# A change to a kernel

A Trainium2 kernel in raw Bass. Each change is traced through the code before it is run; then its result is given, and at the end why.

## The inputs

From the reference program:

~~~python
D_MODEL = 1024
BATCH = 1
SEQ = 512
DEPTH = 2
DEC_BATCH = 8
DEC_SEQ = 8
PAST_LEN = 2048
PAGE_SIZE = 128
HEAD_DIM = 64
N_HEADS = D_MODEL // HEAD_DIM
H_A = N_HEADS // 2
KVH_A = 2
G_A = H_A // KVH_A
H_B = N_HEADS - H_A
CMP_LEN = 32
CMP_STRIDE = 16
CMP_HIDDEN = 2 * HEAD_DIM
SEL_LEN = 64
SEL_TOP = 16
WIN_A = 512
DIL_CONFIGS = ((128, 1), (512, 4), (2048, 16))
WIN_B = 2048
D_FF = 4 * D_MODEL
BLOCK = 128
RMS_EPS = 1e-6
NEG = -1e30
FORCE = 1e9
SCALE = HEAD_DIM ** -0.5
SPLITS = (H_A * HEAD_DIM, 2 * KVH_A * HEAD_DIM, 2 * KVH_A * HEAD_DIM, 2 * KVH_A * HEAD_DIM,
          3 * H_A, H_B * HEAD_DIM, 2 * H_B * HEAD_DIM)
D_IN = sum(SPLITS)
kernel_name = 'nsa_dilated_hybrid_decode'
_drawn_inputs = setup_inputs
def setup_inputs(seed: int = 0) -> dict:
    key = jax.random.key(seed)
    ks = jax.random.split(key, 20)
    n_pages = PAST_LEN // PAGE_SIZE
    n_used = DEC_BATCH * n_pages
    n_pool = -(-(n_used * 5) // 4)
    nrm = jax.random.normal
    f32 = jnp.float32
    page_table = jax.random.permutation(ks[0], n_pool)[:n_used].reshape(DEC_BATCH, n_pages).astype(jnp.int32)
    return {
        'x_prompt': nrm(ks[1], (BATCH, SEQ, D_MODEL), f32),
        'x_sample': nrm(ks[2], (DEC_BATCH, DEC_SEQ, D_MODEL), f32),
        'cache_kv_cmp': nrm(ks[3], (DEPTH, n_pool, PAGE_SIZE, 2, KVH_A, HEAD_DIM), f32),
        'cache_kv_sel': nrm(ks[4], (DEPTH, n_pool, PAGE_SIZE, 2, KVH_A, HEAD_DIM), f32),
        'state_kv_win': nrm(ks[5], (DEPTH, DEC_BATCH, min(WIN_A, PAST_LEN), 2, KVH_A, HEAD_DIM), f32),
        'state_kv_dil': nrm(ks[6], (DEPTH, DEC_BATCH, min(WIN_B, PAST_LEN), 2, H_B, HEAD_DIM), f32),
        'page_table': page_table,
        'norm_attn': 1.0 + 0.02 * nrm(ks[7], (DEPTH, D_MODEL), f32),
        'w_in': nrm(ks[8], (DEPTH, D_MODEL, D_IN), f32) * D_MODEL ** -0.5,
        'cmp_pe': 0.1 * nrm(ks[9], (DEPTH, 2, CMP_LEN, HEAD_DIM), f32),
        'cmp_w1': nrm(ks[10], (DEPTH, 2, CMP_LEN, HEAD_DIM, CMP_HIDDEN), f32) * (CMP_LEN * HEAD_DIM) ** -0.5,
        'cmp_w2': nrm(ks[11], (DEPTH, 2, CMP_HIDDEN, HEAD_DIM), f32) * CMP_HIDDEN ** -0.5,
        'w_out': nrm(ks[12], (DEPTH, D_MODEL, D_MODEL), f32) * D_MODEL ** -0.5,
        'norm_mlp': 1.0 + 0.02 * nrm(ks[13], (DEPTH, D_MODEL), f32),
        'w_up': nrm(ks[14], (DEPTH, D_MODEL, D_FF), f32) * D_MODEL ** -0.5,
        'w_down': nrm(ks[15], (DEPTH, D_FF, D_MODEL), f32) * D_FF ** -0.5,
        'norm_final': 1.0 + 0.02 * nrm(ks[16], (D_MODEL,), f32),
    }
def setup_inputs(seed=0):
    import zlib
    import numpy as np
    out = dict(_drawn_inputs(seed))
    spreads = {}
    factors = {}
    for name, (base, spread) in spreads.items():
        noise = np.random.default_rng([zlib.crc32(name.encode()), seed]).standard_normal(out[name].shape)
        drawn = base * np.exp(spread * noise) if base else spread * noise
        out[name] = __import__('jax').numpy.asarray(drawn.astype(out[name].dtype))
    for name, factor in factors.items():
        out[name] = (out[name] * factor).astype(out[name].dtype)
    return out
~~~

## The kernel

This version passes the check below. Parts that the changes do not touch are left out, as marked.

~~~python
from contextlib import ExitStack
import concourse.bass as bass
import numpy as np
from concourse import mybir
F32 = mybir.dt.float32
I32 = mybir.dt.int32
ALU = mybir.AluOpType
ACT = mybir.ActivationFunctionType
X = mybir.AxisListType.X
ds = bass.ds
P = 128
D = 1024
KT = D // P
DEPTH = 2
SEQ = 512
# ... lines 16 to 22 left out
NT = 5
# ... lines 24 to 38 left out
NZT = 5 * NT
# ... lines 40 to 46 left out
NU = len(UNITS)
U_UP, U_END = 4, NU
WS, SS = 4, 3
STEPS_A, STEPS_D = 8, 4
STEPS, ROUNDS = STEPS_A + STEPS_D, 4
AHEAD, TO_T, TO_PV = 4, 3, 4
STEPS_L = ROUNDS * STEPS
# ... lines 54 to 62 left out
def step_keys(m):
    return (m % 4 + 1) * P
# ... lines 65 to 130 left out
        self.sem, self.per, self.unit = ctx.enter_context(nc.semaphore(name)), per, unit
    def at(self, i, k):
        return i * (self.per * self.unit) + (k * self.unit + 1)
def build(nc, i, o):
    ctx = ExitStack()
    with ctx:
# ... lines 137 to 143 left out
        packed, at = sb("constants", *shape_constants()["constants"].shape), 0
# ... lines 145 to 168 left out
        stat = sb("stat", P, 64)
        sm = sb("sm", P, 64)
# ... lines 171 to 175 left out
        zone = sb("zone", P, 21900)
# ... lines 177 to 188 left out
        W = 11328
        p_bias, p_biasd, p_biasc = part(W, 2, SEQ), part(W + 1024, 2, SEQ), part(W + 7680, 4, 2, 32)
        p_sb = part(W + 2048, 4, 2, SEQ)
# ... lines 192 to 238 left out
        x_tr, x_put, x_h = ev("rows_transposed", 2 * NT), ev("rows_kept", 2 * NT), ev("rows_gained", 2 * NT)
        sq, sq_pair, sq_add = ev("squares", 8), ev("squares_paired", 2), ev("squares_added", 3)
        n_sum, n_eps, n_pow = ev("norm_sums", 1), ev("norm_means", 1), ev("norm_powers", 1)
        n_rec, n_diag, n_scale = ev("norm_inverses", 1), ev("norm_diagonals", 1), ev("norm_scales", 2)
# ... lines 243 to 246 left out
        z_te = ev("z_transposed_kept", NZT)
        z_v = ev("z_values_kept", 3 * NT)
        g_exp = ev("gates_exp", NT)
        g_rdy = ev("gates_ready", 3)
# ... lines 251 to 256 left out
        sg_mm, sg_rdy = ev("sample_gates_product", 1), ev("sample_gates", 3)
        raw_p = load_sem("prompt_chunks_loaded", 4)
        raw_ld = load_sem("raw_loaded", NPG)
        cleared = ev("cleared", 0)
        pb_rdy = ev("compress_bias", 2)
        ct_p, xt_p = ev("prompt_chunks_transposed", 8), ev("prompt_chunks_kept", 8)
        hid_p, hexp_p, hdone_p = ev("prompt_hidden", 2), ev("prompt_hidden_exp", 2), ev("prompt_hidden_done", 2)
        kvc_p, kvc_pk = ev("prompt_compressed", 2), ev("prompt_compressed_kept", 2)
        a_s, a_sb, a_e = ev("scores", STEPS_L), ev("scores_biased", 2 * STEPS_L), ev("probs", 2 * STEPS_L)
        a_w, a_n = ev("row_weights", STEPS_L), ev("probs_weighted", 2 * STEPS_L)
        a_t, a_o = ev("probs_transposed", 2 * STEPS_L), ev("outputs", STEPS_L)
        a_pt = ev("first_head_kept", STEPS_L), ev("second_head_kept", STEPS_L)
        c_s, c_b, c_e, c_w, c_n, c_t, c_k = (ev("chunk_" + n, ROUNDS) for n in (
            "scores", "scores_biased", "probs", "row_weights", "probs_weighted", "probs_transposed", "probsT_kept"))
        a_bias = ev("head_bias", 8)
        a_q, a_g = ev("pair_copies", 12), ev("pair_gates", ROUNDS)
        s_q, s_clear = ev("batch_queries", 1), ev("query_strips_cleared", 1)
# ... lines 274 to 276 left out
        vd_ld = load_sem("dilated_v_loaded", 1)
        td_full, td_used = ev("bank01_full", TD_N), ev("bank01_used", 3)
        sc_full, sc_used = ev("small_banks_full", SC_N), ev("small_banks_used", SC_N)
        h_full, s_hexp, h_done = ev("hidden_full", 2), ev("hidden_exp", 2), ev("hidden_done", 2)
        s_exp = ev("sample_probs", 4)
        s_max = ev("sample_max", 2)
        s_bm = ev("selection_bias", 1)
        s_mask = ev("selection_mask", 1)
        s_gs = ev("group_sums_scaled", 1)
        s_least, s_pad = ev("half_max", 1), ev("selected_padded", 1)
        d_scaled, o_scaled = ev("dilated_out_scaled", 1), ev("sparse_out_scaled", 2)
        oa_full, od_full = ev("sparse_out", 1), ev("dilated_out", 1)
        pts_act, ptk_act = ev("selected_probs_kept", 1), ev("window_dilated_probs_kept", 2)
        out_put = ev("sample_out_kept", 1)
        win_pv = ev("window_out", 1)
        kda_used = ev("dilated_ka_used", 1)
        ch_h = ev("vector_order_hidden", 4)
        ch_l, ch_a, ch_s = ev("vector_order_layer", CH_L), ev("vector_order_prompt", CH_A), ev("vector_order_batch", CH_S)
        s_comb = ev("weights_combined", 4 * NU)
        ma_full, mb_full, mc_full = ev("bank_a_full", 2 * NU), ev("bank_b_full", 3 * NU), ev("bank_c_full", 2 * NU)
        m1_kept, m_taken = ev("m1_kept", NU), ev("unit_banks_taken", 6 * NU)
        x_add, acc_add, r_mul = ev("residual_added", 12 + 32), ev("blocks_added", 24), ev("blocks_scaled", 32)
        th_rdy, td_rdy = ev("h_combined", 20), ev("u_combined", 16)
        u_relu, u_sq = ev("u_relu", 16), ev("u_squared", 16)
        tail = ev("last_weights_used", 1)
        y_tr, y_kept = ev("final_transposed", 2 * NT), [ev(f"final_kept{n}", NT) for n in range(2)]
        fin_out = [load_sem(f"final_stored{n}", 1) for n in range(2)]
        win_out = load_sem("window_state_stored", 0)
        waits_taken_sp, waits_taken_act, waits_taken_pool, waits_taken_pe, waits_taken_dve = (
            ctx.enter_context(nc.semaphore(f"waits_taken_{e}")) for e in ("sp", "act", "pool", "pe", "dve"))
        by_engine = {
# ... lines 308 to 317 stand in the diff
        def begin(eng, name):
            for c in by_engine[name]:
                eng.sem_inc(c.sem, 1)
        block = ctx.enter_context(nc.Block())
        def z_kind(n):
            return Z_CHUNKS[n // NT][0], n % NT
        def in_round(g, m):
            return (g + 1, m - STEPS) if m >= STEPS else (g, m)
        @block.sync
        def _(sp):
            begin(sp, "sync")
            for n in FIRST:
                sp.dma_start(const[n][:], i[n]).then_inc(first_ld.sem, 16)
            for t in range(4):
                sp.dma_start(x_rows[:, t, :], i["x_prompt"][0, t * P:(t + 1) * P, :]).then_inc(x_ld[t].sem, 16)
                if t == 0:
                    sp.dma_start(gains[:].rearrange("p n k -> p (n k)"), i["gains"]).then_inc(gain_ld.sem, 16)
            sp.dma_start(x_rows[0:64, 4, :], i["x_sample"].rearrange("b t d -> (b t) d")).then_inc(x_ld[4].sem, 16)
            with sp.Fori(0, DEPTH) as l:
                L = ds(l, 1)
                def chunk(n, src):
                    if n == 0:
                        sp.wait_ge(tail.sem, tail.at(l, 0))
                    elif n == 1:
                        sp.wait_ge(mc_full.sem, mc_full.at(l, 0))
                    else:
                        sp.wait_ge(z_mm.sem, z_mm.at(l, NT * (n - 1)))
                    width = src.shape[-1]
                    dst = ring[:, n % 2, :].rearrange("p (k c) -> p k c", k=KT)[:, :, 0:width]
                    sp.dma_start(dst, src).then_inc(w_ld[n % 2].sem, 16)
                    copy_state(n)
# ... lines 349 to 412 left out
                sp.wait_ge(z_v.sem, z_v.at(l, 3 * NT))
# ... lines 414 to 449 left out
        def _(act):
# ... lines 451 to 454 left out
            def squares(r, q, odd):
                for e in range(2):
                    if q >= 2:
                        act.wait_ge(sq_add.sem, sq_add.at(r, q - 1))
# ... lines 459 to 507 left out
            def project(l):
                for n in range(NZ):
# ... lines 510 to 513 left out
                    if n >= STG:
                        act.wait_ge(z_tr.sem, z_tr.at(l, min(n - STG + 1, NZT)))
                        act.wait_ge(z_v.sem, z_v.at(l, values_before(n - STG + 1)))
                        act.wait_ge(z_out[n % STG].sem, z_out[n % STG].at(l, store_at[n - STG]))
                    act.wait_ge(z_mm.sem, z_mm.at(l, n + 1))
                    if n == 0:
                        act.wait_ge(n_pow.sem, n_pow.at(l, 1))
                    r = stat[0:R, 8 + t:9 + t]
# ... lines 522 to 535 left out
            def step_probs(l, g, m):
                n, w, slot = g * STEPS + m, step_keys(m), m % 4
                for k in range(2):
                    act.wait_ge(a_sb.sem, a_sb.at(l, 2 * n + k + 1))
                    at = 2 * slot + k
                    nc.scalar.activation(
                        p_sb[:, slot, k, 0:w], p_sb[:, slot, k, 0:w], ACT.Exp, scale=-1.0,
                        bias=stat[:, 16 + at:17 + at], accum_out=stat[:, 32 + at:33 + at]).then_inc(a_e.sem, 1)
            def keep_first_head(l, g, m):
                n, w = g * STEPS + m, step_keys(m)
# ... lines 546 to 548 left out
                copy(p_pt[m % 2][:, 0, 0:w], bank[4][:, 0:w]).then_inc(a_pt[0].sem, 1)
            def keep_pair(l, g, q, B, done):
                act.wait_ge(a_o.sem, a_o.at(l, g * STEPS + done))
                act.sem_inc(waits_taken_act, 1)
                return copy(hT[:, ds(q, 1), 0:SEQ].rearrange("p o c -> p (o c)"), B[:])
            def prompt_steps(l, g, first, last, ends):
                for m in range(first, last):
                    if m < STEPS or not ends:
                        step_probs(l, *in_round(g, m))
                    if m == 6:
                        act.wait_ge(c_b.sem, c_b.at(l, g + 1))
                        nc.scalar.activation(p_c, p_c, ACT.Exp).then_inc(c_e.sem, 1)
                    if m >= TO_T and (m - TO_T < STEPS or not ends):
# ... lines 562 to 565 left out
                    if m == 11:
                        keep_pair(l, g, g, bank[6], STEPS_A).then_inc(og_a.sem, 1)
                    if m == STEPS + TO_PV - 1:
                        keep_pair(l, g, g + 4, bank[7], STEPS).then_inc(og_d.sem, 1)
# ... lines 570 to 581 left out
            with act.Fori(0, DEPTH) as l:
                project(l)
                for s in range(2):
                    act.wait_ge(pb_rdy.sem, pb_rdy.at(l, s + 1))
                    act.wait_ge(hid_p.sem, hid_p.at(l, s + 1))
                    act.wait_ge(hdone_p.sem, hdone_p.at(l, s))
# ... lines 588 to 590 left out
                with act.Fori(0, ROUNDS - 1) as g:
                    prompt_steps(l, g, AHEAD, STEPS + AHEAD, False)
                prompt_steps(l, ROUNDS - 1, AHEAD, STEPS + AHEAD, True)
# ... lines 594 to 601 left out
                def batch(b):
                    it = l * NB + b
                    def probs(scores, n, rows):
                        nc.scalar.activation(scores, scores, ACT.Exp, scale=-1.0, bias=stat[rows, 23 + n:24 + n],
                                             accum_out=stat[rows, 27 + n:28 + n]).then_inc(s_exp.sem, 1)
# ... lines 607 to 623 left out
                    act.wait_ge(s_pad.sem, s_pad.at(it, 1))
# ... lines 625 to 654 left out
            act.wait_ge(n_pow.sem, n_pow.at(DEPTH, 1))
            for t in range(NT):
                R = ROWS[t]
                act.wait_ge(y_tr.sem, y_tr.at(0, 2 * t + 2))
                nc.scalar.activation(x_rows[0:R, t, CH:D], bank[2 * (t % 2) + 1][0:R, :], ACT.Copy,
                                     scale=stat[0:R, 8 + t:9 + t]).then_inc(y_kept[1].sem, 1)
# ... lines 661 to 669 left out
        def _(pool):
            begin(pool, "gpsimd")
            def powers(l, r):
                pool.wait_ge(n_eps.sem, n_eps.at(r, 1))
                pool.sem_inc(waits_taken_pool, 1)
                nc.gpsimd.tensor_tensor(stat[:, 8:8 + NT], stat[:, 0:NT], const["mhalf"][:], ALU.pow).then_inc(
                    n_pow.sem, 1)
            def combine_weights(l, u):
                w_, c_ = wunit[:, u % WS], combos[:, u % SS]
                pool.wait_ge(u_ld[u % WS].sem, u_ld[u % WS].at(l, u // WS + 1))
                kind, c, j = UNITS[u]
                if kind == "up":
                    pool.wait_ge(w_gain.sem, w_gain.at(l, 4 * c + j + 1))
                    pool.sem_inc(waits_taken_pool, 1)
                if u >= SS:
                    pool.wait_ge(mc_full.sem, mc_full.at(l, 2 * (u - SS) + 2))
                nc.gpsimd.tensor_tensor(c_[:, 0], w_[:, 2], w_[:, 3], ALU.add).then_inc(s_comb.sem, 1)
                pool.wait_ge(s_comb.sem, s_comb.at(l, 4 * u + 1))
                pool.sem_inc(waits_taken_pool, 1)
                nc.gpsimd.tensor_tensor(c_[:, 1], c_[:, 0], w_[:, 0], ALU.subtract).then_inc(s_comb.sem, 1)
                nc.gpsimd.tensor_tensor(w_[:, 2], w_[:, 0], w_[:, 2], ALU.subtract).then_inc(s_comb.sem, 1)
                pool.wait_ge(s_comb.sem, s_comb.at(l, 4 * u + 3))
                pool.sem_inc(waits_taken_pool, 1)
                nc.gpsimd.tensor_tensor(c_[:, 2], w_[:, 1], c_[:, 1], ALU.subtract).then_inc(s_comb.sem, 1)
            pool.wait_ge(first_ld.sem, first_ld.at(0, len(FIRST)))
            with pool.Fori(0, DEPTH) as l:
                powers(l, l * 2)
                for n in range(NZ):
                    kind, t = z_kind(n)
                    if kind not in ("cs", "wg", "vb"):
                        continue
                    R = ROWS[t]
                    src, at, w = {"cs": (384, 0, 128), "wg": (128, 128, 128), "vb": (0, 256, 512)}[kind]
                    dst = vst[:, t, at:at + w] if t < 4 else vsm[:, at:at + w]
                    pool.wait_ge(z_stg.sem, z_stg.at(l, n + 1))
                    pool.sem_inc(waits_taken_pool, 1)
                    nc.gpsimd.tensor_copy(dst, stg[0:R, n % STG, src:src + w]).then_inc(z_v.sem, 1)
                pool.wait_ge(c_ld.sem, c_ld.at(0, 2))
                pool.wait_ge(z_te.sem, z_te.at(l, NZT))
# ... lines 709 to 738 stand in the diff
                            pair_copy(p_kd, kbT[:, ds(g, 1), :])
                            pair_copy(p_qd, qbT[:, ds(g, 1), :]).then_inc(a_q.sem, 1)
                        if m == 3:
                            pool.wait_ge(a_o.sem, a_o.at(l, g * STEPS))
                            pool.sem_inc(waits_taken_pool, 1)
                            nc.gpsimd.tensor_copy(p_vd, vst[:, :, ds(256 + g * P, P)]).then_inc(a_q.sem, 1)
                        if m == 6:
                            pool.wait_ge(c_w.sem, c_w.at(l, g + 1))
                            pool.sem_inc(waits_taken_pool, 1)
                            nc.gpsimd.tensor_tensor(
                                p_c.rearrange("p t k n -> p (t k) n"), p_c.rearrange("p t k n -> p (t k) n"),
                                sm[:, 56:64].unsqueeze(2).to_broadcast([P, 8, NCK_P]), ALU.mult).then_inc(c_n.sem, 1)
                        if m == 9 and more:
# ... lines 752 to 760 stand in the diff
                pool.wait_ge(og_d.sem, og_d.at(l, ROUNDS))
                pool.sem_inc(waits_taken_pool, 1)
                def batch_queries(b):
                    for a, block in ((0, 0), (0, 1), (0, 3), (1, 1), (1, 3), (2, 0)):
                        half = min(block, 1)
                        to = strips[:, a, :].rearrange("p (q x) -> p q x", q=4)[:, :, 0:P].rearrange(
                            "p q (g w) -> p q g w", g=4)[:, :, :, 8 * block:8 * block + 2]
                        nc.gpsimd.tensor_copy(to, qdb[:, :, ds(b, 1), 4 * half:4 * half + 4, :].rearrange(
                            "p q o t k -> p q (o t) k"))
                    nc.gpsimd.tensor_copy(q_s[:], qd[:, ds(b, 1), :].rearrange("p o r -> p (o r)")).then_inc(
                        s_q.sem, 1)
                def pad(it):
                    pool.wait_ge(s_q.sem, s_q.at(it, 1))
                    pool.sem_inc(waits_taken_pool, 1)
                    nc.gpsimd.memset(s_sel[high, PAST // 2:PAST // 2 + 64], -NEG).then_inc(s_pad.sem, 1)
                def selection_bias(it):
                    pool.wait_ge(s_pad.sem, s_pad.at(it, 1))
                    pool.wait_ge(s_mask.sem, s_mask.at(it, 1))
                    pool.sem_inc(waits_taken_pool, 1)
                    nc.gpsimd.tensor_tensor(
                        biasm.rearrange("p (j c) -> p j c", j=16), const["b_sel"][:].rearrange("p (j c) -> p j c", j=16),
                        stat[:, 32:48].unsqueeze(2).to_broadcast([P, 16, 64]), ALU.add).then_inc(s_bm.sem, 1)
                nc.gpsimd.memset(strips.rearrange("p a x -> p (a x)"), 0.0).then_inc(s_clear.sem, 1)
                pool.wait_ge(s_clear.sem, s_clear.at(l, 1))
                pool.sem_inc(waits_taken_pool, 1)
                batch_queries(0)
                pad(l * NB)
                with pool.Fori(0, NB - 1) as b:
                    it = l * NB + b
                    selection_bias(it)
                    pool.wait_ge(sc_full.sem, sc_full.at(it, SC_SEL + 2))
                    pool.wait_ge(td_full.sem, td_full.at(it, TD_SD + 1))
                    pool.sem_inc(waits_taken_pool, 1)
                    batch_queries(b + 1)
                    pool.wait_ge(s_exp.sem, s_exp.at(it, EX_SEL))
                    pool.sem_inc(waits_taken_pool, 1)
# ... lines 797 to 799 left out
                pool.sem_inc(waits_taken_pool, 1)
# ... lines 801 to 807 left out
        def _(pe):
# ... lines 809 to 823 left out
            def norm_sums(r, odd, B):
                ones, S = const["all_ones"][:], B[:, 400:400 + NT]
                pe.wait_ge(sq_add.sem, sq_add.at(r, 3))
# ... lines 827 to 836 left out
            def norm_scales(l):
                ones = const["all_ones"][:]
                pe.wait_ge(n_diag.sem, n_diag.at(l, 1))
# ... lines 840 to 878 left out
            def unit(l, u):
# ... lines 880 to 903 left out
                pe.wait_ge(s_comb.sem, s_comb.at(l, 4 * u + 4))
# ... lines 905 to 924 left out
            def z_transposes(l, n):
# ... lines 926 to 931 left out
                if n >= 2:
                    pe.wait_ge(z_te.sem, z_te.at(l, n - 1))
# ... lines 934 to 957 left out
            def chunk_transposes(l, s):
                n = NCK_P
                for j in range(4):
                    u = 4 * s + j
                    pe.wait_ge(xt_p.sem, xt_p.at(l, max(u - 1, 0)))
# ... lines 963 to 968 left out
            def prompt_hidden(l, s):
                n = NCK_P
                pe.wait_ge(xt_p.sem, xt_p.at(l, 4 * s + 4))
# ... lines 972 to 978 left out
            def step_scores(l, g, m):
                n, w, t = g * STEPS + m, step_keys(m), m % 4
                q, kT = (p_q, (ksT, kwT)[m // 4]) if m < STEPS_A else (p_qd, p_kd)
                if m == 0:
                    pe.wait_ge(a_q.sem, a_q.at(l, 3 * g + 1))
                if m == STEPS_A:
                    pe.wait_ge(a_q.sem, a_q.at(l, 3 * g + 2))
                if not isinstance(n, int) or n >= 2:
                    pe.wait_ge(a_sb.sem, a_sb.at(l, 2 * n - 2))
# ... lines 988 to 990 left out
                last.then_inc(a_s.sem, 1)
            def step_transposes(l, g, m):
                n, w, slot = g * STEPS + m, step_keys(m), m % 4
                for k in range(2):
                    pe.wait_ge(a_n.sem, a_n.at(l, 2 * n + k + 1))
                    if not isinstance(n, int) or n >= 1:
                        pe.wait_ge(a_pt[k].sem, a_pt[k].at(l, n))
                    pe.sem_inc(waits_taken_pe, 1)
                    for c in range(w // P):
                        last = tr(bank[4 + k][:, c * P:(c + 1) * P], p_sb[:, slot, k, c * P:(c + 1) * P], ident[:])
                    last.then_inc(a_t.sem, 1)
            def step_outputs(l, g, m):
                n, w, t = g * STEPS + m, step_keys(m), m % 4
                for k in range(2):
                    pe.wait_ge(a_pt[k].sem, a_pt[k].at(l, n + 1))
                if m == 0:
                    pe.wait_ge(og_a.sem, og_a.at(l, g))
                if m == STEPS_A:
                    pe.wait_ge(a_q.sem, a_q.at(l, 3 * g + 3))
                pe.sem_inc(waits_taken_pe, 1)
                for c in range(w // P):
                    for k, rows in enumerate((low, high)):
                        if m < STEPS_A:
                            at = m // 4 * P + k * HD
                            v, B, first = vst[:, c, at:at + HD], bank[6], m == 0
                        else:
                            v, B, first = p_vd[:, c, k * HD:(k + 1) * HD], bank[7], m == STEPS_A
# ... lines 1018 to 1027 left out
            def chunk_probs_transposes(l, g):
                pe.wait_ge(c_n.sem, c_n.at(l, g + 1))
# ... lines 1030 to 1037 left out
            def prompt_steps(l, g, first, last, ends):
                for m in range(first, last):
                    if m < STEPS or not ends:
# ... lines 1041 to 1043 left out
                    if m >= TO_T and (m - TO_T < STEPS or not ends):
# ... lines 1045 to 1053 left out
            pe.wait_ge(x_h.sem, x_h.at(0, 2 * NT))
            with pe.Fori(0, DEPTH) as l:
# ... lines 1056 to 1061 left out
                pe.wait_ge(z_te.sem, z_te.at(l, NZT))
                for s in range(2):
                    prompt_hidden(l, s)
                pe.wait_ge(hdone_p.sem, hdone_p.at(l, 1))
# ... lines 1066 to 1069 left out
                pe.wait_ge(hdone_p.sem, hdone_p.at(l, 2))
# ... lines 1071 to 1074 left out
                pe.wait_ge(sg_rdy.sem, sg_rdy.at(l, 1))
                pe.sem_inc(waits_taken_pe, 1)
                mm(bank[6][:, 0:192], const["tsel"][:], gb, start=True, stop=True).then_inc(sg_mm.sem, 1)
                pe.wait_ge(kvc_pk.sem, kvc_pk.at(l, 2))
                pe.wait_ge(z_te.sem, z_te.at(l, NZT))
                pe.wait_ge(z_v.sem, z_v.at(l, 3 * NT))
                pe.wait_ge(sg_rdy.sem, sg_rdy.at(l, 2))
# ... lines 1082 to 1085 left out
                with pe.Fori(0, ROUNDS - 1) as g:
                    prompt_steps(l, g, AHEAD, STEPS + AHEAD, False)
                prompt_steps(l, ROUNDS - 1, AHEAD, STEPS + AHEAD, True)
# ... lines 1089 to 1097 left out
                def batch(it, more):
                    pe.wait_ge(td_used.sem, td_used.at(it, 0))
                    pe.wait_ge(s_q.sem, s_q.at(it, 1))
# ... lines 1101 to 1180 left out
                    for j in range(ND_TILES):
                        if j == ND_A:
                            pe.wait_ge(s_least.sem, s_least.at(it, 1))
                            mm(bank[SC_BANK[SC_LEAST]][:, 0:1], const["other_half"][:], sm[:, 19:20], start=True,
# ... lines 1185 to 1208 left out
                    mm(B[:, 0:1], const["both_halves"][:], stat[:, 31:32], start=True, stop=True,
                       skip_group_check=True).then_inc(sc_full.sem, 1)
                    if more:
# ... lines 1212 to 1225 left out
                    if more:
# ... lines 1227 to 1239 left out
                    if more:
# ... lines 1241 to 1269 left out
        def _(dve):
# ... lines 1271 to 1278 left out
            def norm_means(r, B):
                S = B[:, 400:400 + NT]
                dve.wait_ge(n_sum.sem, n_sum.at(r, 1))
                dve.sem_inc(waits_taken_dve, 1)
                V.tensor_scalar(stat[:, 0:4], S[:, 0:4], EPS, None, ALU.add)
                V.tensor_scalar(stat[0:64, 4:5], S[0:64, 4:5], EPS, None, ALU.add).then_inc(n_eps.sem, 1)
            def norm_diagonal(l, r):
                dve.wait_ge(n_eps.sem, n_eps.at(r, 1))
                V.reciprocal(stat[:, 8:8 + NT], stat[:, 0:NT]).then_inc(n_rec.sem, 1)
                dve.wait_ge(n_rec.sem, n_rec.at(l, 1))
                dve.sem_inc(waits_taken_dve, 1)
                V.tensor_tensor(scales[:, 0:4, :], ident[:].unsqueeze(1).to_broadcast([P, 4, P]),
                                stat[:, 8:12].unsqueeze(2).to_broadcast([P, 4, P]), ALU.mult)
                V.tensor_scalar(scales[0:64, 4, 0:64], ident[0:64, 0:64], stat[0:64, 12:13], None, ALU.mult).then_inc(
                    n_diag.sem, 1)
            def add_squares(r, q, odd):
# ... lines 1295 to 1297 left out
                if q == 0:
                    V.tensor_tensor(xsum[odd], xsq[odd][:, 0, 0, :], xsq[odd][:, 0, 1, :], ALU.add).then_inc(sq_add.sem, 1)
                    return
                dve.wait_ge(sq_add.sem, sq_add.at(r, q))
                dve.sem_inc(waits_taken_dve, 1)
                v = xsq[odd][:, q % 2, 0, :]
                V.tensor_tensor(v, v, xsq[odd][:, q % 2, 1, :], ALU.add).then_inc(sq_pair.sem, 1)
                dve.wait_ge(sq_pair.sem, sq_pair.at(r, q))
                dve.sem_inc(waits_taken_dve, 1)
                V.tensor_tensor(xsum[odd], xsum[odd], v, ALU.add).then_inc(sq_add.sem, 1)
            def combine_tokens(l, B, T, ready, first, q):
                b11, b12, b21, b22 = B[:, 0:4, 0:HALF], B[:, 0:4, HALF:TOK], B[:, 4:8, 0:HALF], B[:, 4:8, HALF:TOK]
                if q in (1, 3):
                    dve.wait_ge(ready.sem, ready.at(l, first + q))
                    dve.sem_inc(waits_taken_dve, 1)
                one, two = ((b12, b11), (b22, T[:, 0]), (b22, b12), (b21, T[:, 1]))[q]
                V.tensor_tensor(T[:, q], one, two, ALU.subtract).then_inc(ready.sem, 1)
            def combine_tile(l, j):
                b11, b12, b21, b22 = xT[:, j, 0:HALF], xT[:, j, HALF:TOK], xT[:, 4 + j, 0:HALF], xT[:, 4 + j, HALF:TOK]
                dve.wait_ge(x_add.sem, x_add.at(l, 3 * j + 3))
                for q, (one, two) in enumerate(((b12, b11), (b22, t_d[:, 0, j]), (b22, b12), (b21, t_d[:, 1, j]))):
                    if q in (1, 3):
                        dve.wait_ge(th_rdy.sem, th_rdy.at(l, 4 + 4 * j + q))
                        dve.sem_inc(waits_taken_dve, 1)
# ... lines 1322 to 1327 left out
            def taken(l, u, n):
                dve.wait_ge(m_taken.sem, m_taken.at(l, 6 * u + n))
                dve.sem_inc(waits_taken_dve, 1)
            def take_first(l, u):
# ... lines 1332 to 1336 left out
                dve.sem_inc(waits_taken_dve, 1)
                V.tensor_tensor(m16, B_, m1, ALU.add).then_inc(m_taken.sem, 1)
                dve.wait_ge(ma_full.sem, ma_full.at(l, 2 * u + 2))
                dve.sem_inc(waits_taken_dve, 1)
# ... lines 1341 to 1350 left out
                dve.sem_inc(waits_taken_dve, 1)
                V.tensor_tensor(m167, B_, m1, ALU.add).then_inc(m_taken.sem, 1)
            def take_rest(l, u):
# ... lines 1354 to 1361 left out
                def add(n, v):
# ... lines 1363 to 1371 left out
                    if c == 2 and n:
                        v = acc
                        dve.wait_ge(acc_add.sem, acc_add.at(l, 12 + 3 * j + n))
                        dve.sem_inc(waits_taken_dve, 1)
                    if c == 2:
                        v = acc
                    V.tensor_tensor(v, v, bank[6 + half][:, 0:HALF], ALU.mult).then_inc(r_mul.sem, 1)
                    dve.wait_ge(r_mul.sem, r_mul.at(l, 4 * (4 * (c - 2) + j) + n + 1))
                    dve.sem_inc(waits_taken_dve, 1)
# ... lines 1381 to 1386 left out
                dve.sem_inc(waits_taken_dve, 1)
# ... lines 1388 to 1392 left out
                dve.sem_inc(waits_taken_dve, 1)
# ... lines 1394 to 1398 left out
                dve.sem_inc(waits_taken_dve, 1)
# ... lines 1400 to 1403 left out
            def z_keep(l, n):
# ... lines 1405 to 1409 left out
                if t < 4:
# ... lines 1411 to 1414 left out
                    else:
                        last = V.tensor_scalar((qaT if kind == "qa" else qbT)[:, :, cols], by4, SCALE, None, ALU.mult)
# ... lines 1417 to 1420 left out
                else:
                    for k in range(2):
                        rows = slice(64 * k, 64 * k + 64)
                        if kind == "qa":
                            for g in range(4):
                                last = V.tensor_scalar(qd[rows, :, 32 * k + 8 * g:32 * k + 8 * g + 8],
                                                       by4[rows, g, 0:64].rearrange("p (b t) -> p b t", b=NB),
                                                       SCALE, None, ALU.mult)
                        else:
                            last = V.tensor_scalar(qdb[rows, :, :, :, k].rearrange("p q b t -> p q (b t)"),
                                                   by4[rows, :, 0:64], SCALE, None, ALU.mult)
                last.then_inc(z_te.sem, 1)
            def hidden(order, n, s, src, done):
# ... lines 1434 to 1437 left out
                V.scalar_tensor_tensor(hid[:, s, 0:2 * n], src[:, 0:2 * n], cbias[:, s:s + 1],
                                       he[:, 0:2 * n], ALU.add, ALU.mult).then_inc(done.sem, 1)
            def sparse_bias(g):
                for k in range(2):
                    slope = slopes[:, ds(8 * k + g * 2, 1)]
                    V.tensor_scalar(p_biasc[:, :, k, :], const["ndc"][:].rearrange("p (t n) -> p t n", t=4), slope, None, ALU.mult)
                    last = V.tensor_scalar(p_bias[:, k, :], const["nd"][:], slope, None, ALU.mult)
                last.then_inc(a_bias.sem, 1)
            def dilated_bias(g):
                for k in range(2):
                    last = V.scalar_tensor_tensor(p_biasd[:, k, :], const["nd"][:], slopes[:, ds(g * 4 + (2 * k + 1), 1)],
                                                  const["lnb"][:], ALU.mult, ALU.add)
                last.then_inc(a_bias.sem, 1)
            def step_bias(l, g, m):
                n, w, slot = g * STEPS + m, step_keys(m), m % 4
                if m == 0:
                    dve.wait_ge(a_bias.sem, a_bias.at(l, 2 * g + 1))
                if m == STEPS_A:
                    dve.wait_ge(a_bias.sem, a_bias.at(l, 2 * g + 2))
                if not isinstance(n, int) or n >= 4:
                    dve.wait_ge(a_t.sem, a_t.at(l, 2 * n - 6))
                dve.wait_ge(a_s.sem, a_s.at(l, n + 1))
                dve.sem_inc(waits_taken_dve, 1)
                for k in range(2):
                    at = 16 + 2 * slot + k
                    V.tensor_tensor_reduce(
                        p_sb[:, slot, k, 0:w], bank[2 * (m % 2) + k][:, 0:w],
                        (p_bias if m < STEPS_A else p_biasd)[:, k, SEQ - w:SEQ], -1.0, BIG,
                        ALU.add, ALU.min, stat[:, at:at + 1]).then_inc(a_sb.sem, 1)
            def step_weights(l, g, m):
                n, slot = g * STEPS + m, m % 4
                dve.wait_ge(a_e.sem, a_e.at(l, 2 * n + 2))
# ... lines 1470 to 1475 stand in the diff
                if not isinstance(n, int) or n >= 2:
                    dve.wait_ge(a_o.sem, a_o.at(l, n - 1))
                V.tensor_copy(p_pt[m % 2][:, 1, 0:w], bank[5][:, 0:w]).then_inc(a_pt[1].sem, 1)
            def chunk_bias(l, g, order):
                v = p_c.rearrange("p t k n -> p (t k) n")
                dve.wait_ge(c_s.sem, c_s.at(l, g + 1))
                V.tensor_tensor(v, bank[7][:, 0:256].rearrange("p (a n) -> p a n", a=8),
                                p_biasc.rearrange("p t k n -> p (t k) n"), ALU.add).then_inc(order.sem, 1)
                dve.wait_ge(order.sem, order.next())
                V.tensor_reduce(sm[:, 40:48], v, X, ALU.max).then_inc(order.sem, 1)
                dve.wait_ge(order.sem, order.next())
                V.tensor_tensor(v, v, sm[:, 40:48].unsqueeze(2).to_broadcast([P, 8, NCK_P]), ALU.subtract).then_inc(c_b.sem, 1)
            def chunk_weights(l, g, order):
                dve.wait_ge(c_e.sem, c_e.at(l, g + 1))
                V.tensor_reduce(sm[:, 48:56], p_c.rearrange("p t k n -> p (t k) n"), X, ALU.add).then_inc(order.sem, 1)
                dve.wait_ge(order.sem, order.next())
                dve.sem_inc(waits_taken_dve, 1)
                V.reciprocal(sm[:, 48:56], sm[:, 48:56]).then_inc(order.sem, 1)
                dve.wait_ge(order.sem, order.next())
                dve.sem_inc(waits_taken_dve, 1)
                dve.wait_ge(a_g.sem, a_g.at(l, g + 1))
                dve.sem_inc(waits_taken_dve, 1)
                V.tensor_tensor(sm[:, 56:64], stat[:, 40:64].rearrange("p (a e) -> p a e", e=3)[:, :, 0], sm[:, 48:56], ALU.mult).then_inc(c_w.sem, 1)
            def prompt_steps(l, g, first, last, ends):
                order = Order(ch_a, l, g * 4)
                for m in range(first, last):
                    if m < STEPS or not ends:
                        step_bias(l, *in_round(g, m))
                    if m >= 1 and (m - 1 < STEPS or not ends):
                        step_weights(l, *in_round(g, m - 1))
                    if m == 4:
                        dve.wait_ge(a_sb.sem, a_sb.at(l, 2 * STEPS * g))
# ... lines 1508 to 1512 left out
                    if m == STEPS_A + 1 and not ends:
                        dve.wait_ge(a_sb.sem, a_sb.at(l, 2 * (STEPS * g + STEPS_A)))
                        sparse_bias(g + 1)
                    if m >= TO_T and (m - TO_T < STEPS or not ends):
                        keep_second_head(l, *in_round(g, m - TO_T))
            V.memset(stat[:], 1.0)
            V.memset(topk[:], 0.0)
            V.memset(sm[:], BIG)
# ... lines 1521 to 1523 left out
            V.memset(qdb[:], 0.0).then_inc(cleared.sem, 1)
            dve.wait_ge(cleared.sem, cleared.at(0, 1))
            dve.wait_ge(first_ld.sem, first_ld.at(0, len(FIRST)))
            dve.wait_ge(gain_ld.sem, gain_ld.at(0, 1))
            for t in range(NT):
                R = ROWS[t]
                for half in range(2):
                    dve.wait_ge(x_put.sem, x_put.at(0, 2 * t + half + 1))
                    V.tensor_tensor(hT[:, half * 4:half * 4 + 4, t * P:t * P + R],
                                    xT[:, half * 4:half * 4 + 4, t * P:t * P + R],
                                    gains[:, 0, half * 4:half * 4 + 4].unsqueeze(2).to_broadcast([P, 4, R]),
                                    ALU.mult).then_inc(x_h.sem, 1)
            for q in range(3):
                add_squares(0, q, 0)
            with dve.Fori(0, DEPTH) as l:
# ... lines 1539 to 1544 left out
                V.tensor_scalar(gate[0:64, 4, :], gate[0:64, 4, :], 1.0, None, ALU.add).then_inc(g_rdy.sem, 1)
                dve.wait_ge(g_rdy.sem, g_rdy.at(l, 1))
                V.reciprocal(gate[:, 0:4, :], gate[:, 0:4, :])
                V.reciprocal(gate[0:64, 4, :], gate[0:64, 4, :]).then_inc(g_rdy.sem, 1)
                dve.wait_ge(g_rdy.sem, g_rdy.at(l, 2))
                dve.wait_ge(c_ld.sem, c_ld.at(0, 2))
                first_chunk_gates = gate[:, 0, :].rearrange("p (a e) -> p a e", e=3)[:, :, 0]
                V.tensor_scalar(first_chunk_gates, first_chunk_gates, const["okrow"][:], None, ALU.mult).then_inc(g_rdy.sem, 1)
                dve.wait_ge(g_rdy.sem, g_rdy.at(l, 3))
# ... lines 1554 to 1558 left out
                for s in range(2):
                    for j in range(4):
                        u = 4 * s + j
                        dve.wait_ge(ct_p.sem, ct_p.at(l, u + 1))
                        V.tensor_copy(xt[s][:, j // 2, j % 2 * 4:j % 2 * 4 + 4, :].rearrange("p j n -> p (j n)"),
                                      bank[u % 2][:, 0:4 * NCK_P]).then_inc(xt_p.sem, 1)
                for s in range(2):
                    dve.wait_ge(hid_p.sem, hid_p.at(l, s + 1))
                    V.tensor_copy(cbias[:, s:s + 1], bank[2 + s][:, 2 * NCK_P:2 * NCK_P + 1])
                    V.tensor_scalar(ncbias[:, s:s + 1], bank[2 + s][:, 2 * NCK_P:2 * NCK_P + 1], -1.0, None,
                                    ALU.mult).then_inc(pb_rdy.sem, 1)
                for s in range(2):
                    dve.wait_ge(hexp_p.sem, hexp_p.at(l, s + 1))
                    hidden(lay, NCK_P, s, bank[2 + s], hdone_p)
                V.tensor_tensor(
                    gb.rearrange("p (b e) -> p b e", b=NB), const["bsel"][:].unsqueeze(2).to_broadcast([64, NB, 24]),
                    gate[0:64, 4:5, :].to_broadcast([64, NB, 24]), ALU.mult).then_inc(sg_rdy.sem, 1)
                dve.wait_ge(kvc_p.sem, kvc_p.at(l, 1))
                V.tensor_copy(ktcp[low, 0, :], bank[4][low, 0:NCK_P])
                V.tensor_copy(ktcp[high, 1, :], bank[4][high, 0:NCK_P]).then_inc(kvc_pk.sem, 1)
                dve.wait_ge(kvc_p.sem, kvc_p.at(l, 2))
                V.tensor_copy(vcp[0:NCK_P, 0:HD], bank[5][0:NCK_P, 0:HD])
                V.tensor_copy(vcp[NCK_P:2 * NCK_P, HD:P], bank[5][NCK_P:2 * NCK_P, HD:P]).then_inc(kvc_pk.sem, 1)
                dve.wait_ge(sg_mm.sem, sg_mm.at(l, 1))
                V.tensor_tensor(gm, bank[6][:, 0:192], const["hsel"][:], ALU.mult).then_inc(sg_rdy.sem, 1)
                dve.wait_ge(sg_rdy.sem, sg_rdy.at(l, 2))
                V.tensor_reduce(sgate[:], gm.rearrange("p (b h e) -> p b e h", b=NB, h=8), X, ALU.add).then_inc(
                    sg_rdy.sem, 1)
                dve.wait_ge(sg_rdy.sem, sg_rdy.at(l, 3))
                dve.sem_inc(waits_taken_dve, 1)
# ... lines 1589 to 1591 left out
                with dve.Fori(0, ROUNDS - 1) as g:
                    prompt_steps(l, g, AHEAD, STEPS + AHEAD, False)
                prompt_steps(l, ROUNDS - 1, AHEAD, STEPS + AHEAD, True)
                def hidden_batch(it):
                    horder = Order(ch_h, it)
                    for s in range(2):
# ... lines 1598 to 1602 left out
                        V.scalar_tensor_tensor(
                            hid[:, s, :].rearrange("p (k n) -> p k n", k=2),
                            bank[HID_BANK[s]][:, 0:258].rearrange("p (k n) -> p k n", k=2)[:, :, 1:129], cbias[:, s:s + 1],
                            he.rearrange("p (k n) -> p k n", k=2), ALU.add, ALU.mult).then_inc(h_done.sem, 1)
                    if horder.k != 4:
                        raise ValueError(horder.k)
                def batch(b):
# ... lines 1610 to 1612 left out
                    def new_scores(dst, src, bias, least):
                        V.scalar_tensor_tensor(dst, src, -1.0, bias, ALU.mult, ALU.add).then_inc(order.sem, 1)
# ... lines 1615 to 1618 left out
                    def small(n):
                        dve.wait_ge(sc_full.sem, sc_full.at(it, n + 1))
                        dve.sem_inc(waits_taken_dve, 1)
                        return bank[SC_BANK[n]]
                    def step(last):
                        last.then_inc(order.sem, 1)
                        dve.wait_ge(order.sem, order.next())
                        dve.sem_inc(waits_taken_dve, 1)
                    V.tensor_copy(ktc, small(SC_KTC)[:, 0:P]).then_inc(sc_used.sem, 1)
                    V.tensor_copy(vc, small(SC_VC)[:, 0:P]).then_inc(sc_used.sem, 1)
                    negated(s_c, small(SC_S)[low, 0:P], const["b_cmp"][:], stat[low, 24:25]).then_inc(sc_used.sem, 1)
                    negated(s_win[:, 0:WIN], small(SC_WIN)[high, :], const["b_win"][high, :], sm[high, 22:23]).then_inc(
                        sc_used.sem, 1)
                    dve.wait_ge(s_exp.sem, s_exp.at(it, EX_CMP))
                    step(V.reciprocal(sm[low, 8:9], stat[low, 28:29]))
                    V.tensor_scalar(gs[:], const["gsum"][:], sm[low, 8:9], None, ALU.mult).then_inc(s_gs.sem, 1)
                    B = small(SC_NEW)
                    new_scores(s_sel[low, PAST // 2:PAST // 2 + 64], B[low, 64:128], const["nb_newa"][low, new], sm[low, 18:19])
                    new_scores(s_win[:, WIN:WIN + 64], B[high, 0:64], const["nb_newa"][high, new],
                               sm[high, 23:24]).then_inc(sc_used.sem, 1)
                    dve.wait_ge(sc_used.sem, sc_used.at(it, SC_NEW + 1))
                    V.tensor_reduce(stat[high, 24:25], sm[high, 22:24], X, ALU.min).then_inc(s_max.sem, 1)
                    dve.wait_ge(td_full.sem, td_full.at(it, TD_SD + 1))
                    dve.sem_inc(waits_taken_dve, 1)
                    negated(s_d[:, 0:384], bank[TD_SD % 2][:, 0:384], const["b_dil"][:], sm[:, 24:25])
                    step(new_scores(s_d[:, 384:448], bank[TD_SD % 2][:, 384:448], const["nb_newd"][:, new], sm[:, 25:26]))
                    V.tensor_reduce(stat[:, 26:27], sm[:, 24:26], X, ALU.min).then_inc(td_used.sem, 1)
# ... lines 1646 to 1655 left out
                    V.tensor_scalar(stat[low, 32:48], sc_b[low, 0:16], NEG / 2, NEG, ALU.is_gt, ALU.mult)
                    V.tensor_scalar(stat[high, 32:48], sc_b[high, 16:32], NEG / 2, NEG, ALU.is_gt, ALU.mult).then_inc(
# ... lines 1658 to 1661 left out
                    dve.sem_inc(waits_taken_dve, 1)
                    V.reciprocal(sm[:, 9:10], stat[:, 28:29])
                    step(V.reciprocal(sm[:, 15:16], stat[:, 30:31]))
                    dve.wait_ge(s_bm.sem, s_bm.at(it, 1))
                    for u in range(2):
                        cols = slice(u * 512, (u + 1) * 512)
                        negated(s_sel[:, cols], small(SC_SEL + u)[:], biasm[:, cols], sm[:, 16 + u:17 + u]).then_inc(
                            sc_used.sem, 1)
                    dve.wait_ge(sc_used.sem, sc_used.at(it, SC_SEL + 2))
                    V.tensor_reduce(sm[:, 19:20], sm[:, 16:19], X, ALU.min).then_inc(s_least.sem, 1)
                    V.tensor_tensor(sm[:, 26:27], sm[:, 9:10], sgate[:, ds(b, 1), 0], ALU.mult)
                    dve.wait_ge(s_least.sem, s_least.at(it, 1))
                    V.tensor_tensor(stat[:, 27:28], small(SC_LEAST)[:, 0:1], sm[:, 19:20], ALU.min).then_inc(sc_used.sem, 1)
                    dve.wait_ge(sc_used.sem, sc_used.at(it, SC_LEAST + 1))
                    dve.sem_inc(s_max.sem, 1)
                    def own_rows(e, src, weight):
                        V.scalar_tensor_tensor(
                            o_own[:, e, :].rearrange("p (k d) -> p k d", k=2), src.rearrange("p (k d) -> p k d", k=2),
                            weight, const["own_kv"][:].unsqueeze(2).to_broadcast([P, 2, HD]),
                            ALU.mult, ALU.mult).then_inc(o_scaled.sem, 1)
                    dve.wait_ge(od_full.sem, od_full.at(it, 1))
                    dve.sem_inc(waits_taken_dve, 1)
                    V.scalar_tensor_tensor(
                        d_own.rearrange("p (h d) -> p h d", h=8), bank[7][:].rearrange("p (h d) -> p h d", h=8),
                        sm[:, 15:16], const["own_head"][:].unsqueeze(2).to_broadcast([P, 8, HD]),
                        ALU.mult, ALU.mult).then_inc(d_scaled.sem, 1)
                    dve.wait_ge(win_pv.sem, win_pv.at(it, 1))
                    dve.sem_inc(waits_taken_dve, 1)
                    own_rows(0, bank[6][:, 0:P], sm[:, 26:27])
                    dve.wait_ge(td_full.sem, td_full.at(it, TD_PTS + 1))
                    dve.sem_inc(waits_taken_dve, 1)
# ... lines 1693 to 1695 left out
                    V.reciprocal(sm[:, 10:11], B[:, 0:1]).then_inc(sc_used.sem, 1)
                    dve.wait_ge(sc_used.sem, sc_used.at(it, SC_SUM + 1))
                    dve.sem_inc(waits_taken_dve, 1)
                    step(V.tensor_tensor(sm[:, 27:28], sm[:, 10:11], sgate[:, ds(b, 1), 1], ALU.mult))
                    dve.wait_ge(oa_full.sem, oa_full.at(it, 1))
                    dve.sem_inc(waits_taken_dve, 1)
                    own_rows(1, bank[3][:, 0:P], sm[:, 27:28])
# ... lines 1703 to 1736 left out
            dve.wait_ge(n_pow.sem, n_pow.at(DEPTH, 1))
            dve.sem_inc(waits_taken_dve, 1)
            for t in range(NT):
                R = ROWS[t]
                dve.wait_ge(y_tr.sem, y_tr.at(0, 2 * t + 1))
                V.tensor_scalar(x_rows[0:R, t, 0:CH], bank[2 * (t % 2)][0:R, :], stat[0:R, 8 + t:9 + t], None,
                                ALU.mult).then_inc(y_kept[0].sem, 1)
# ... lines 1744 to 1804 left out
~~~

## The check

Each version is built for the chip and then run in the instruction-level simulator with its race detector on. The run must end, and the outputs must be finite and agree with the reference within bounds. A version can fail by a data race, a semaphore race, a deadlock, NaN or inf, wrong values, a read of memory that it has not written, or a refusal by the build. The simulator fills memory that was never written with NaN and refuses most reads of bytes that still belong to an earlier tile.

## Change 1, to the kernel above

~~~diff
--- before.py
+++ after.py
@@ -308,10 +308,10 @@
             "sync": [first_ld, *x_ld, gain_ld, comp_ld, *w_ld, *u_ld, copies, raw_p, raw_ld, sel_ld,
                      win_ld, kda_ld, kdb_ld, vd_ld, win_out],
             "scalar": [c_ld, x_put, sq, h_rdy, w_gain, m1_kept, z_stg, g_exp, hexp_p, a_e, a_pt[0], c_e, c_k, og_a, og_d, s_hexp, s_exp, pts_act, ptk_act, u_relu, u_sq, y_kept[1], *z_out, *fin_out],
-            "gpsimd": [n_pow, z_v, s_bm, s_comb, a_q, a_g, a_n, c_n, s_q, s_clear, s_pad],
+            "gpsimd": [n_pow, z_v, s_bm, s_comb, a_q, a_g, c_n, s_q, s_clear, s_pad],
             "tensor": [x_tr, n_sum, n_scale, z_mm, z_tr, sg_mm, ct_p, hid_p, kvc_p, a_s, a_t, a_o, c_s, c_t, td_full,
                        h_full, sc_full, oa_full, od_full, ma_full, mb_full, mc_full, tail, y_tr, win_pv, kda_used],
-            "vector": [cleared, x_h, sq_pair, sq_add, n_eps, n_rec, n_diag, z_te, g_rdy, sg_rdy, pb_rdy, xt_p, hdone_p, kvc_pk, a_sb, a_w, a_pt[1], c_b, c_w, a_bias,
+            "vector": [cleared, x_h, sq_pair, sq_add, n_eps, n_rec, n_diag, z_te, g_rdy, sg_rdy, pb_rdy, xt_p, hdone_p, kvc_pk, a_sb, a_w, a_n, a_pt[1], c_b, c_w, a_bias,
                        td_used, sc_used, s_max, s_mask, s_gs, h_done, s_least, d_scaled, o_scaled, out_put, ch_l, ch_a, ch_s, ch_h, m_taken, x_add, acc_add, r_mul, th_rdy, td_rdy,
                        y_kept[0]],
         }
@@ -709,30 +709,13 @@
                 pool.sem_inc(waits_taken_pool, 1)
                 def pair_copy(to, rows):
                     return nc.gpsimd.tensor_copy(to, rows.rearrange("p o c -> p (o c)"))
-                def weigh(g, m):
-                    n, w, slot = g * STEPS + m, step_keys(m), m % 4
-                    pool.wait_ge(a_w.sem, a_w.at(l, n + 1))
-                    pool.sem_inc(waits_taken_pool, 1)
-                    for k in range(2):
-                        p = p_sb[:, slot, k, 0:w]
-                        inverse = sm[:, 2 * slot + k:2 * slot + k + 1]
-                        if m < STEPS_A:
-                            last = nc.gpsimd.tensor_scalar(p, p, inverse, p_gate[:, m % 4, k, 1 + m // 4:2 + m // 4],
-                                                           ALU.mult, ALU.mult)
-                        else:
-                            last = nc.gpsimd.tensor_scalar(p, p, inverse, None, ALU.mult)
-                        last.then_inc(a_n.sem, 1)
                 p_gate = stat[:, 40:64].rearrange("p (t k e) -> p t k e", t=4, k=2)
-                def pair_round(g, more):
-                    pool.wait_ge(a_n.sem, a_n.at(l, 2 * STEPS * g))
-                    pool.sem_inc(waits_taken_pool, 1)
+                def gates_of(g):
                     for k in range(2):
                         last = nc.gpsimd.tensor_copy(p_gate[:, :, k], gate[:, 0:4, ds(g * 3 + 12 * k, 3)])
                     last.then_inc(a_g.sem, 1)
-                    pool.wait_ge(a_g.sem, a_g.at(l, g + 1))
-                    pool.sem_inc(waits_taken_pool, 1)
+                def pair_round(g, more):
                     for m in range(STEPS):
-                        weigh(g, m)
                         if m == 1:
                             pool.wait_ge(a_s.sem, a_s.at(l, g * STEPS))
                             pool.sem_inc(waits_taken_pool, 1)
@@ -752,9 +735,13 @@
                             pool.wait_ge(a_s.sem, a_s.at(l, g * STEPS + STEPS_A))
                             pool.sem_inc(waits_taken_pool, 1)
                             pair_copy(p_q, qaT[:, ds(g + 1, 1), :]).then_inc(a_q.sem, 1)
+                            pool.wait_ge(a_n.sem, a_n.at(l, 2 * (STEPS * g + STEPS_A)))
+                            pool.sem_inc(waits_taken_pool, 1)
+                            gates_of(g + 1)
                 pair_copy(p_q, qaT[:, 0:1, :]).then_inc(a_q.sem, 1)
                 pool.wait_ge(g_rdy.sem, g_rdy.at(l, 3))
                 pool.sem_inc(waits_taken_pool, 1)
+                gates_of(0)
                 with pool.Fori(0, ROUNDS - 1) as g:
                     pair_round(g, True)
                 pair_round(ROUNDS - 1, False)
@@ -1470,6 +1457,18 @@
                 dve.sem_inc(waits_taken_dve, 1)
                 out, sums = sm[:, 2 * slot:2 * slot + 2], stat[:, 32 + 2 * slot:34 + 2 * slot]
                 V.reciprocal(out, sums).then_inc(a_w.sem, 1)
+                dve.wait_ge(a_w.sem, a_w.at(l, n + 1))
+                if m == 0:
+                    dve.wait_ge(a_g.sem, a_g.at(l, g + 1))
+                dve.sem_inc(waits_taken_dve, 1)
+                w, p_gate = step_keys(m), stat[:, 40:64].rearrange("p (t k e) -> p t k e", t=4, k=2)
+                for k in range(2):
+                    p, inverse = p_sb[:, slot, k, 0:w], sm[:, 2 * slot + k:2 * slot + k + 1]
+                    if m < STEPS_A:
+                        last = V.tensor_scalar(p, p, inverse, p_gate[:, m % 4, k, 1 + m // 4:2 + m // 4], ALU.mult, ALU.mult)
+                    else:
+                        last = V.tensor_scalar(p, p, inverse, None, ALU.mult)
+                    last.then_inc(a_n.sem, 1)
             def keep_second_head(l, g, m):
                 n, w = g * STEPS + m, step_keys(m)
                 dve.wait_ge(a_t.sem, a_t.at(l, 2 * n + 2))
~~~

### Trace

1. The diff, hunk by hunk.
 - `by_engine`: `a_n` moves from the gpsimd list to the vector list, so its opening increment comes from DVE.
 - Pool: `weigh` is deleted, with its waits on `a_w`. The round-start wait on `a_n` and the Pool wait on `a_g` go too. `gates_of(g)` copies `gate` into `p_gate`, which is `stat[:, 40:64]`.
 - Pool: `gates_of(g + 1)` runs at m == 9 behind an `a_n` wait, and `gates_of(0)` runs after `g_rdy`.
 - DVE: `step_weights` scales `p_sb[:, slot, k, 0:w]` in place using `sm` and `p_gate`, waits on `a_w` and, at m == 0, on `a_g`, and increments `a_n` twice.

2. Counts. `at(i, k)` is i * per + k + 1, with the 1 coming from `begin`. `a_n` has per = 96. DVE runs `step_weights` once for each of 48 steps, two increments each, giving 96. `a_g` has per = 4: one from `gates_of(0)` and three from m == 9 under `more`, giving 4. `a_q` is untouched: 1 + 4 + 4 + 3 = 12. No Pool increment of `a_n` remains, so the semaphore has one incrementing engine. The counts close.

3. Does DVE read its reciprocal too early? The Trainium skill's VectorE page says the DRAIN does not make a same-engine read-after-write safe. The reciprocal does `.then_inc(a_w.sem, 1)`, and `dve.wait_ge(a_w.sem, a_w.at(l, n + 1))` follows immediately. At n = 0 in layer 0 the wait is for 2: the opening 1 plus this increment. At n = 47 it is for 49. Closed by that wait.

4. Are `p_sb` values final when scaled? `a_e.at(l, 2n + 2)` covers both exponentials of step n. PE transposes wait for `a_n.at(l, 2n + k + 1)`, one per head in the same k order. Slot reuse: step n + 4 overwrites the slot after `a_t.at(l, 2(n + 4) - 6)` = `a_t.at(l, 2n + 2)`, and that transpose waited on both `a_n` increments. The same chain covers reuse of `sm[:, 2 * slot + k]`. Closed.

5. Operands. `tensor_scalar` has one SBUF tensor and up to two `[P, 1]` scalars. `inverse` is `sm[:, 0..7]`. For m = 0 and 7 the gate column e is 1 and 2, inside 3. The scalars come from buffers handled as fp32, and input and output coincide exactly. No PSUM is touched. For m >= 8 the second scalar is None. DVE already uses both kinds of operand. Legal on the printed lines.

6. Who fills `p_gate` before its first read? `gates_of(0)` follows `g_rdy.at(l, 3)`. Both copies precede the `a_g` increment on the Pool queue, and DVE waits for `a_g.at(l, 1)` at m == 0. For a register g, `in_round(g, 12)` gives (g + 1, 0), so DVE waits for `a_g.at(l, g + 2)`, the increment of `gates_of(g + 1)`. Steps 1 to 7 follow in DVE order. Closed.

7. Can `gates_of(g + 1)` overwrite gates still in use? Readers in round g are the weights of steps 0 to 7 and `chunk_weights(g)`. Pool waits for `a_n.at(l, 2 * (12g + 8))`: for g = 0, 16 increments, exactly steps 0 to 7. The chunk reader ends with `c_w`, for which Pool waited at m == 6. In layer 1, `gates_of(0)` follows a `g_rdy` that DVE raises after the earlier layer. `selection_bias` read `stat[:, 32:48]` there, but DVE waited on `s_bm` in each batch before going on. Closed.

8. Deadlock? DVE iteration m handles bias m and weights m - 1. In round g, weights 7 run at m = 8 and the next round's weights 0 at m = 13. Pool's gate copy needs `a_n` from m = 8, `a_s` through step 7, and `c_w`. Round 0: DVE m = 13 waits for `a_g` 2, and Pool m = 9 needs 16 increments already made. Middle round g = 1: Pool m = 3 needs `a_o.at(l, 12)`. Its step 11 needs DVE's keep at m = 14 of round 0, which lies past DVE's m = 13 wait, and that wait needs only Pool round 0. Last round: `ends` stops weights at step 11 and no gate copy is needed. The exact place of the chunk work on DVE is left out (1508 to 1512). The visible dependencies form no cycle.

9. Deleting `weigh` also removes a pacing wait. At g = 0 Pool now reaches m == 1 and m == 3 at once, because `a_s.at(0, 0)` and `a_o.at(0, 0)` need only the opening increments. Does the `p_vd` copy read `vst` safely? Pool wrote `vst` with `z_v` increments. Formerly `a_w.at(l, 1)` implied PE's scores, and PE waited on `z_v.at(l, 3 * NT)`. Now the printed Pool waits include `z_te.at(l, NZT)` and `g_rdy.at(l, 3)`. ACT's staging waits on `z_v.at(l, values_before(n - STG + 1))` may carry the order if enough tiles follow the `vb` chunk. The chunk order and STG are left out. Pool's cores each handle their own partitions, and this copy keeps partitions, so the cross-core staleness the Trainium skill's GPSIMD page warns of does not arise. How the detector treats this pair is not shown. Open.

10. The same early start lets `p_kd`, `p_qd` and `p_vd` be written while compression still runs. Do these share zone bytes with compression buffers? `p_bias`, `p_biasd`, `p_sb` and `p_biasc` have printed offsets; the destinations here do not. `p_q` was already written this early. No overlap can be shown. For g >= 1 the waits `a_s.at(l, 12g)` and `a_o.at(l, 12g)` protect the previous readers. `p_q` at m == 9 is guarded by `a_s.at(l, 12g + 8)`. Open only for g = 0.

11. Other removed effects. At m == 6 Pool reads `p_c` and `sm[:, 56:64]` after `c_w`, which follows `c_e` and the reciprocal. After the last round it waits for `og_d.at(l, ROUNDS)`, which follows all outputs and thus all `a_n` increments. Writes to `strips` therefore stay behind the prompt steps. Closed.

12. Weighing. The arithmetic, counts, gate reuse and progress all hold. The riskiest new access on the printed lines is the gate overwrite at m == 9, closed by `a_n.at(l, 2 * (STEPS * g + STEPS_A))` together with the `c_w` wait at m == 6. Steps 9 and 10 leave a real chance of a data race in round 0, resting on unseen chunk order and placement. No printed line proves one. The forecast is a pass, with a data race as the main alternative.

Verdict before the run: it passes the check (chance of passing: 60 in 100).

### Result

The version failed with a data race.

~~~text
RaceCondition: Single-core race (core 0)
READ(zone) without proper synchronization with prior op WRITE(zone) which is Pool instruction #18, but this READ is only synchronized with Pool instructions through #17.
Prior Instruction I-3585 :  PL TensorCopy out=[dt.float32@zone_set+8192:[[21900, 128], [1, 512]]] in=[dt.float32@zone_set+20452:[[21900, 128], [1, 512]]]  update:S[z_values_kept]++1
Current Instruction I-3650 :  PL TensorCopy out=[dt.float32@zone_set+20196:[[21900, 128], [1, 512]]] in=[dt.float32@zone_set:R[Pool_tmp_3657][[21900, 128], [768, 4], [1, 128]]]  update:S[pair_copies]++1
~~~

## Trying a fix

Step 9 found this: the `pair_copies` READ, I-3650, is the `p_vd` copy of `vst`; Pool WRITE #18, I-3585, incremented `z_values_kept`, while the READ is synchronized only through #17. Restoring `weigh`'s `a_w` waits before both early copies also covers step 10, unlike a lone `z_v` wait.

~~~diff
--- before.py
+++ after.py
@@ -718,4 +718,5 @@
                     for m in range(STEPS):
                         if m == 1:
+                            pool.wait_ge(a_w.sem, a_w.at(l, g * STEPS + 2))
                             pool.wait_ge(a_s.sem, a_s.at(l, g * STEPS))
                             pool.sem_inc(waits_taken_pool, 1)
@@ -723,4 +724,5 @@
                             pair_copy(p_qd, qbT[:, ds(g, 1), :]).then_inc(a_q.sem, 1)
                         if m == 3:
+                            pool.wait_ge(a_w.sem, a_w.at(l, g * STEPS + 4))
                             pool.wait_ge(a_o.sem, a_o.at(l, g * STEPS))
                             pool.sem_inc(waits_taken_pool, 1)
~~~

`a_w` follows scores, and PE waited for `z_v.at(l, 3 * NT)` before them, so the `vst` writes are ordered. The message shows `p_vd` at 20196 overlapping staging at 20452; the same waits guard that reuse. No count changes. Both waits stood in `weigh`, and steps 1 and 3 need none of the copies they delay, so deadlock is unlikely. A hidden gate race on DVE remains the main risk. Chance of passing: 86 in 100.

The patched version passed the check.

The pass confirms that the restored `a_w` waits cure the fault for the check; the patched version was not run on a chip. They add more order than the named pair needs: they recur in every round and last until the reciprocals of steps 1 and 3, giving up Pool's early copies. That they also cover step 10, or that a lone `z_v` wait would not, rests partly on left-out lines. Neither wait was tested alone.

## Why change 1 failed

The checker wants a semaphore path or an explicit drain even between two Pool instructions when one reads bytes that the other wrote. Before the change, `weigh(0, 0)` gave Pool that path: `a_w.at(l, 1)` follows `a_e`, `a_sb` and step 0's scores, which PE issued after its wait for `z_v.at(l, 3 * NT)`.

For the named pair a chip is likely unharmed (not run): each Q7 core rereads its own partitions, and the Trainium skill's GPSIMD page places the stale read between different cores.

On a chip. For the named pair only the checker objects; by the code and the pages no harm to the result on a chip follows from that pair (not run).

The trace in hindsight. Step 9 reached the right pair and the right lost path, then left it "Open", and step 12 forecast a pass because "No printed line proves one". Step 9 allowed that ACT's `values_before(n - STG + 1)` might cover the gap. That argument is bounded: `n` counts staged tiles, and by its index and the name `values_before` the last tile's wait looks back STG tiles, so ACT's staging waits cover no values copy made from the last STG tiles. The only printed waits for the full `z_v.at(l, 3 * NT)` are on SP and PE, and no printed wait left on Pool before m == 3 of round 0 depends on PE's. Chunk order is unprinted, yet a race was the better forecast. Step 12 also named the gate overwrite at m == 9 as the riskiest new access; the riskier one was the `p_vd` read that step 9 had left open.

Step 9 also left the checker's treatment of a Pool pair undecided. The kernel's `s_comb` and `s_clear` waits, Pool waiting on its own increments, pointed to the strict reading.

Step 10's worry about shared zone bytes had some ground: the operands in the message show the `p_vd` destination overlapping the staging bytes that the earlier copy reads. The race reported is the one on `vst`, however. In the patched version the `p_kd`, `p_qd` and `p_vd` writes wait for scores that follow PE's `kvc_pk.at(l, 2)` wait.

To carry over. When work moves off an engine, list what each deleted wait implied transitively for the instructions that stay, and try the first trip, where `at(l, 0)` waits ask for nothing new. For Pool, include pairs in its own queue that touch the same bytes.
